# A change to a kernel

A Trainium2 kernel in raw Bass. Each change is traced through the code before it is run; then its result is given, and at the end why.

## The inputs

From the reference program:

~~~python
D_MODEL = 1024
BATCH = 1
SEQ = 128
DEPTH = 2
DEC_BATCH = 1
DEC_SEQ = 128
PAST_LEN = 128
F32 = jnp.float32
GRID_W = 64
HEAD_DIM = 64
HEADS_PER_GROUP = D_MODEL // (4 * HEAD_DIM)
MIX_WIDTH = 4 * HEADS_PER_GROUP * HEAD_DIM
WIN_HEADS = HEADS_PER_GROUP
WIN_KV_HEADS = WIN_HEADS // 2
WINDOW = 128
BLOCK = 128
DIFF_HEADS = HEADS_PER_GROUP
DIFF_HALF = HEAD_DIM // 2
MLA_HEADS = HEADS_PER_GROUP
MLA_Q_RANK = 3 * D_MODEL // 16
MLA_KV_RANK = D_MODEL // 8
MLA_NOPE = HEAD_DIM
MLA_ROPE = HEAD_DIM // 2
MLA_VDIM = HEAD_DIM
NA_HEADS = HEADS_PER_GROUP
NA_ROWS = 8
NA_COLS = 16
D_FF = ((8 * D_MODEL // 3 + 127) // 128) * 128
N_EXPERTS = 8
TOP_K = 2
D_FF_EXPERT = 7 * D_MODEL // 2
ROPE_THETA = 10000.0
EPS = 1e-6
NEG_INF = -1e30
DENSE_KEY_LIMIT = 2048
Q_BLOCK = 128
IN_WIDTH = sum(IN_SIZES)
kernel_name = 'hybrid_diffusion_parallel_heads_step'
~~~

The reference program's inputs, by name, type and shape:

~~~text
x_prompt: float32 [1, 128, 1024]
x_sample: float32 [1, 128, 1024]
cache_win_k: float32 [1, 2, 2, 128, 64]
cache_win_v: float32 [1, 2, 2, 128, 64]
cache_diff_k: float32 [1, 2, 4, 128, 64]
cache_diff_v: float32 [1, 2, 4, 128, 64]
cache_mla_ckv: float32 [1, 2, 128, 128]
cache_mla_kpe: float32 [1, 2, 128, 32]
cache_na_k: float32 [1, 2, 4, 128, 64]
cache_na_v: float32 [1, 2, 4, 128, 64]
c: float32 [1, 1024]
c_ctx: float32 [1024]
w_ada: float32 [2, 1024, 6144]
b_ada: float32 [2, 6144]
norm_mix_pre: float32 [2, 1024]
norm_mix_post: float32 [2, 1024]
norm_ffn_pre: float32 [2, 1024]
norm_ffn_post: float32 [2, 1024]
w_in: float32 [2, 1024, 2400]
w_o: float32 [2, 1024, 1024]
win_sink: float32 [2, 4]
diff_lq1: float32 [2, 32]
diff_lk1: float32 [2, 32]
diff_lq2: float32 [2, 32]
diff_lk2: float32 [2, 32]
diff_subln: float32 [2, 64]
mla_q_norm: float32 [2, 192]
mla_kv_norm: float32 [2, 128]
mla_wuq: float32 [2, 192, 384]
mla_wukv: float32 [2, 128, 512]
na_rpb: float32 [2, 4, 15, 31]
ffn_w_gate: float32 [1, 1024, 2816]
ffn_w_up: float32 [1, 1024, 2816]
ffn_w_down: float32 [1, 2816, 1024]
moe_router: float32 [1, 1024, 8]
moe_w_gate: float32 [1, 8, 1024, 3584]
moe_w_up: float32 [1, 8, 1024, 3584]
moe_w_down: float32 [1, 8, 3584, 1024]
~~~

## The kernel

This version passes the check below. Parts that the changes do not touch are left out, as marked.

~~~python
import math
from contextlib import ExitStack
import numpy as np
import concourse.bass as bass
from concourse import mybir
F32 = mybir.dt.float32
F32R = mybir.dt.float32r
I32 = mybir.dt.int32
ALU = mybir.AluOpType
ACT = mybir.ActivationFunctionType
AX = mybir.AxisListType.X
P = 128
D = 1024
KT = D // P
DEPTH = 2
EPS = 1e-6
GRID_W = 64
HD = 64
NA_COLS = 16
RPB_R, RPB_C = 15, 31
IN_W = 2400
# ... lines 22 to 26 left out
NRAW = 6
NSPL = 2
WIN_N = 480
NWIN = IN_W // WIN_N
# ... lines 31 to 33 left out
QA, KA, VA, QB, KB, VB, CQ, CKV, KPE, QD, KD, VD = 0, 256, 384, 512, 768, 1024, 1280, 1472, 1600, 1632, 1888, 2144
C_ID, C_UP, C_ONE, C_IOTA, C_ANTI, C_MASK = 0, 128, 256, 384, 512, 640
C_COS64, C_SIN64, C_COS32, C_SIN32, C_REV8, C_NEGH, C_SEL = 768, 832, 896, 928, 960, 968, 970
C_N = C_SEL + 2
KEYS = {"A": 0, "B0": 1, "B1": 2, "D": 3, "C": 5, "rope": 7}
QZ = {"A": 0, "D": 1, "C": 2, "B0": 3, "B1": 4, "rope": 5}
O_COL = {"A": 0, "B0": 256, "B1": 384, "C": 512, "D": 768}
K_WK, K_DK, K_NK, K_CKV, K_KPE, K_N = 0, 128, 384, 640, 768, 800
# ... lines 42 to 49 stand in the diff
    i = np.arange(P)
    c[:, C_ID:C_ID + P] = np.eye(P)
    c[:, C_UP:C_UP + P] = i[:, None] < i[None, :]
# ... lines 53 to 72 left out
def stream():
    units = []
    for l in range(DEPTH):
        if l == 0:
            units += [("ada", 0, n) for n in (4, 5, 6, 7, 0, 1, 2, 3)]
            units += [("win", 0, n) for n in range(2 * NWIN)]
        else:
# ... lines 80 to 90 stand in the diff
STREAM = stream()
ADA = [u for u in STREAM if u[0] == "ada"]
SPLIT = [u for u in STREAM if u[0] != "ada"]
AT = {u: r for r, u in enumerate(STREAM)}
FFN_R, FFN_U = AT["ffn", 0, 0], SPLIT.index(("ffn", 0, 0))
MOE_R, MOE_U = len(STREAM), len(SPLIT)
SECTIONS = [(l, k) for l in range(DEPTH) for k in (1, 0, 2, 3, 4, 5)]
CHUNKS = [(l, 2 * k + i) for l, k in SECTIONS for i in range(2)]
# ... lines 99 to 102 left out
SECTIONS = [(l, k) for l in range(DEPTH) for k in (1, 0, 2, 3, 4, 5)]
CHUNKS = [(l, 2 * k + i) for l, k in SECTIONS for i in range(2)]
# ... lines 105 to 112 left out
def wo_u(l, j):
    return SPLIT.index(("wo", l, 0)) + 2 * j
# ... lines 115 to 118 left out
def bcast_row(src, l, n, parts=P):
    return bass.AP(tensor=src.tensor, offset=l * n, ap=[[0, parts], [1, n]])
def program(nc, ins, outs):
# ... lines 122 to 125 left out
    with ExitStack() as ctx:
# ... lines 127 to 133 left out
        REGION = 11904
        region_at = nc.sbuf_base
        region = sb("region", [P, REGION])
        def region_r(name, o, shape):
            return nc.alloc_sbuf_tensor_at(name, shape, F32R, offset=region_at + 4 * o)
        y_hi, y_lo = region_r("y_hi", 5120, [P, D]), region_r("y_lo", 9216, [P, D])
        back = region_r("back", 8704, [P, 2, P])
# ... lines 141 to 147 stand in the diff
        mod = sb("mod", [P, DEPTH, 6, KT, 2])
        mtmp = sb("mtmp", [P, KT, 2])
        bcol = sb("bcol", [P, DEPTH, 6, KT])
        gcol = sb("gcol", [P, 4, DEPTH, KT])
        stat = sb("stat", [P, 144])
        par = sb("par", [P, R_N])
        small = sb("small", [P, 256])
# ... lines 155 to 166 left out
        proj = [region[:, s * IN_W:(s + 1) * IN_W] for s in range(2)]
# ... lines 168 to 170 left out
        v_mla = [region[:, o2 + 256 * s:o2 + 256 + 512 * s] for s in range(2)]
        bm = region[:, o2 + 768:o2 + 1280]
        vcache = region[:, o2 + 1280:o2 + 1280 + V_ALL]
        o3 = o2 + 1280 + V_ALL
# ... lines 175 to 181 stand in the diff
        hT = [region[:, D * s:D * (s + 1)] for s in range(2)]
        hrow = [region[:, 2048 + D * s:2048 + D * (s + 1)] for s in range(2)]
        sil = region[:, 4096:4608]
        hid = region[:, 4608:5120]
# ... lines 186 to 192 left out
        kp4 = [xn[:, 0, 384:512], xn[:, 1, 0:128], xn[:, 1, 128:256]]
# ... lines 194 to 201 left out
        ps = ctx.enter_context(nc.psum_tensor("ps", [P, 8, 512], F32))
        def ident(n=P):
            return cst[0:n, C_ID:C_ID + n]
        def h_of(l, which):
            return hT if which else hTn
        raw_in = [sem(f"raw_in{i}") for i in range(NRAW)]
# ... lines 208 to 211 left out
        in_layer = [sem("in_layer0"), sem("in_layer1")]
# ... lines 213 to 215 left out
        ada_used, row_evac, mod_ready, diag_ready = sem("ada_unit_used"), sem("row_evac"), sem("mod_ready"), sem("gate_diag_ready")
        nsq, nrs, nxn, nT, nh, nhi, nlo = (sem(n) for n in ("norm_sq", "norm_rstd", "norm_rows", "norm_T", "norm_h", "norm_hi", "norm_lo"))
        win_evac = [sem("win_evac0"), sem("win_evac1")]
        roped, kp4_ready = sem("roped"), [sem("kp4_ready0"), sem("kp4_ready1")]
        csq, crs = sem("c_sq"), sem("c_rstd")
        cnorm = sem("c_norm")
        m_done = sem("moe_done")
        qr_ready = sem("qr_ready")
        prep_mm = [sem("prep_mm0"), sem("prep_mm1")]
        prep_evac = [sem("prep_evac0"), sem("prep_evac1")]
        scores, sm_bias, probs_ready, pT, pt_evac, o_mm, o_evac = (sem(n) for n in ("scores", "softmax_bias", "probs_ready", "probs_T", "probs_T_evac", "o_mm", "o_evac"))
        sink_d, sink_e = sem("sink_arg"), sem("sink_exp")
        lam_s, lam_e = sem("lam_sums"), sem("lam_exp")
        dsq, drs, o_ready, oT, o_hi, o_lo = (sem(n) for n in ("diff_sq", "diff_rstd", "o_ready", "o_T", "o_hi", "o_lo"))
# ... lines 230 to 235 left out
        out_ctx = [sem("out_ctx0"), sem("out_ctx1")]
        out_x = sem("out_x")
        pool_step, act_step, dve_step = sem("pool_step"), sem("act_step"), sem("dve_step")
# ... lines 239 to 247 stand in the diff
            return P * (1 + s)
        def prep_copies(s, step, b):
            nk, k = nk_of(s), keys[s]
            def halves(i, src):
                return [(qz[64 * g:64 * g + 64, s, i, g:4:2, :],
                         ps[64 * g:64 * g + 64, b, src:src + 256].rearrange("p (r q) -> p r q", r=2)) for g in range(2)]
            def quarters(i):
                return [(qz[32 * j:32 * j + 32, s, i, j, :], ps[32 * j:32 * j + 32, b, 0:P]) for j in range(4)]
            def blocks(n, count=1):
                return k[:, KEYS[n] * nk:(KEYS[n] + count) * nk]
            def pairs(n, src, nks):
                return (blocks(n, 2).rearrange("p (r k) -> p r k", r=2)[:, :, nks:nks + src.shape[2]], src)
            if step == "A":
                return halves(QZ["A"], 0) + [(blocks("A"), ps[:, b, 256:256 + nk])]
            if step in ("B0", "B1"):
                return quarters(QZ[step]) + [(blocks(step), ps[:, b, P:P + nk])]
            if step == "D":
                return halves(QZ["D"], 0) + [pairs("D", ps[:, b, 256:512].rearrange("p (r k) -> p r k", r=2), 0)]
            if step == "Dc":
# ... lines 267 to 279 stand in the diff
            if j:
                return [(proj[s][:, o:o + WIN_N], src[:, 0:WIN_N])]
            return [(proj[s][:, 0:256].rearrange("p (r g d) -> p r g d", r=2, g=2),
# ... lines 283 to 304 left out
        def _(sp):
            def slot_free(r):
# ... lines 307 to 309 left out
                if before is None:
                    sp.wait_ge(lo_done, r - NRAW - MOE_R + MOE_U + 1)
# ... lines 312 to 423 left out
        def _(pool):
            steps = [0]
            def link(i):
                steps[0] += 1
                i.then_inc(pool_step, 1)
                pool.wait_ge(pool_step, steps[0])
            pool.dma_start(rows_c[0:8, :], c_ctx.rearrange("(k n) -> k n", k=KT)).then_inc(in_c, 16)
            pool.dma_start(rows_c[8:16, :], c_lat[0].rearrange("(k n) -> k n", k=KT)).then_inc(in_c, 16)
            pool.dma_start(cst[:, :], consts).then_inc(in_cst, 16)
# ... lines 433 to 449 left out
            def post(l, which):
                for s in range(2):
                    q = 4 * l + 2 * which + s
                    pool.wait_ge(psq, q + 1)
                    o = 24 + 3 * q
                    rstd(stat[:, o + 2:o + 3], stat[:, o + 1:o + 2], stat[:, o:o + 1], D, prs)
# ... lines 456 to 463 stand in the diff
                                 (kcache[:, K_NK:K_NK + 256], cnk), (vcache[:, V_W:V_W + 128], cwv),
                                 (vcache[:, V_D:V_D + 256], cdv), (vcache[:, V_N:V_N + 256], cnv)):
                    pool.dma_start(dst.rearrange("p (h d) -> p h d", d=HD),
                                   src[0, l].rearrange("h t d -> t h d")).then_inc(q, 16)
                pool.dma_start(kcache[:, K_CKV:K_CKV + 128], cckv[0, l]).then_inc(q, 16)
                pool.dma_start(kcache[:, K_KPE:K_KPE + 32], ckpe[0, l]).then_inc(q, 16)
                for i in range(2):
                    src = wuq_d[l, 96 * i:96 * i + 96, :].rearrange("p (h d) -> p h d", h=4)
                    o = 384 * i
                    pool.dma_start(wuq[0:96, o:o + 256].rearrange("p (h d) -> p h d", h=4), src[:, :, 0:HD]).then_inc(q, 16)
                    pool.dma_start(wuq[0:96, o + 256:o + 384].rearrange("p (h d) -> p h d", h=4), src[:, :, HD:96]).then_inc(q, 16)
                src = wukv_d[l].rearrange("p (h d) -> p h d", h=4)
                pool.dma_start(wukv[:, 0:256].rearrange("p (h d) -> p h d", h=4), src[:, :, 0:HD]).then_inc(q, 16)
                pool.dma_start(wukv[:, 256:512].rearrange("p (h d) -> p h d", h=4), src[:, :, HD:P]).then_inc(q, 16)
                for o, n, v in ((R_SINK, 4, win_sink), (R_LAM, 32, lq1), (R_LAM + 32, 32, lk1), (R_LAM + 64, 32, lq2),
                                (R_LAM + 96, 32, lk2), (R_SUB, 64, subln), (R_QN, QR, q_norm), (R_KVN, P, kv_norm)):
                    pool.dma_start(par[:, o:o + n], bcast_row(v, l, n)).then_inc(q, 16)
# ... lines 481 to 486 left out
            def context_outputs(l):
                pool.wait_ge(win_evac[0], NWIN * (l + 1))
                for o, n, dst in ((KA, 2, nwk), (VA, 2, nwv), (KB, 4, ndk), (VB, 4, ndv), (KD, 4, nnk), (VD, 4, nnv)):
                    pool.dma_start(dst[0, l].rearrange("h t d -> t h d"),
                                   proj[0][:, o:o + n * HD].rearrange("p (h d) -> p h d", d=HD)).then_inc(out_ctx[l], 16)
                pool.dma_start(nkpe[0, l], proj[0][:, KPE:KPE + 32]).then_inc(out_ctx[l], 16)
                pool.wait_ge(cnorm, 2 * l + 1)
                pool.dma_start(nckv[0, l], proj[0][:, CKV:CKV + P]).then_inc(out_ctx[l], 16)
# ... lines 495 to 524 left out
        def _(act):
# ... lines 526 to 534 left out
            def split_to(end):
                for u in range(split[0], end):
                    hi(0, u)
                split[0] = max(split[0], end)
            steps = [0]
            def link(i):
                steps[0] += 1
                i.then_inc(act_step, 1)
                act.wait_ge(act_step, steps[0])
            act.wait_ge(in_c, 32)
            act.activation(rows_s, rows_c, ACT.Silu).then_inc(cond_silu, 1)
            def rows(l, c):
                q = CHUNKS.index((l, c))
                if c % 2 == 0 and q >= 4:
                    act.wait_ge(col_T, q // 2 - 1)
                act.wait_ge(ada_used, 2 * q + 2)
                act.activation(mrow[:, q // 2 % 2, 512 * (c % 2):512 * (c % 2) + 512], row_ps(q), ACT.Copy).then_inc(row_evac, 1)
            def norm_rows(l, which):
                for s in range(2):
                    q = 4 * l + 2 * which + s
                    if q < 2:
                        act.wait_ge(in_x[s], 16)
                    else:
                        act.wait_ge(x_upd, q - 1)
                    act.activation(xn[:, s, :], x[:, s, :], ACT.Square, accum_out=stat[:, 3 * q:3 * q + 1]).then_inc(nsq, 1)
                for s in range(2):
                    q = 4 * l + 2 * which + s
                    act.wait_ge(nrs, q + 1)
                    act.activation(xn[:, s, :], x[:, s, :], ACT.Copy, scale=stat[:, 3 * q + 2:3 * q + 3]).then_inc(nxn, 1)
# ... lines 564 to 566 left out
                    act.activation(x_hi[:, s, :], h_of(l, which)[s], ACT.Copy).then_inc(nhi, 1)
            def prep(l, k):
# ... lines 569 to 575 stand in the diff
                it, s = ITEMS[i // 2], i % 2
                act.wait_ge(sm_bias, 10 * l + i + 1)
                nk = nk_of(s)
                biased = it == "D" and s == 1
                for h in range(4):
                    src = probs[:, s, h, 0:nk] if biased else score_view(s)[:, h, :]
# ... lines 582 to 587 left out
            def post_sq(l, which):
                for s in range(2):
                    q = 4 * l + 2 * which + s
                    if q < 6:
                        act.wait_ge(used, y_end(l, which))
                        src, dst = ps[:, 2 + 2 * s:4 + 2 * s, :], junk.rearrange("p (a b) -> p a b", a=2)
                    else:
                        src, dst = acc[s], junk
                    if s:
                        act.wait_ge(psq, q)
                    act.activation(dst, src, ACT.Square, accum_out=stat[:, 24 + 3 * q:25 + 3 * q]).then_inc(psq, 1)
            def gate_rows(l, which, s):
                q = 4 * l + 2 * which + s
                act.wait_ge(gb, q + 1)
                act.activation(xn[:, s, :].rearrange("p (a b) -> p a b", a=2), ps[:, 0:2, :], ACT.Copy).then_inc(gbs, 1)
# ... lines 603 to 682 left out
            for l in range(DEPTH):
# ... lines 684 to 692 left out
                for j in range(NWIN):
# ... lines 694 to 697 left out
                    last.then_inc(win_evac[0], 1)
                act.wait_ge(win_evac[0], NWIN * (l + 1))
                for s in range(2):
                    if s:
                        act.wait_ge(win_evac[1], NWIN * (l + 1))
                    o, r = 192 * s, 48 + 6 * (2 * l + s)
                    act.activation(xn[:, 0, o:o + QR], proj[s][:, CQ:CQ + QR], ACT.Square, accum_out=stat[:, r:r + 1])
                    act.activation(otmp[:, 128 * s:128 * s + P], proj[s][:, CKV:CKV + P], ACT.Square,
                                   accum_out=stat[:, r + 1:r + 2]).then_inc(csq, 1)
# ... lines 707 to 738 stand in the diff
                if l == 0:
                    ffn()
# ... lines 741 to 754 left out
        def _(dve):
            steps, split = [0], [0]
            def link(i):
                steps[0] += 1
                i.then_inc(dve_step, 1)
                dve.wait_ge(dve_step, steps[0])
            def lo(t, c):
# ... lines 762 to 765 left out
                dve.tensor_sub(split_lo(c, n), raw[:, raw_of(c) % NRAW, n], split_hi(c, n)).then_inc(lo_done, 1)
            def split_to(end):
                for u in range(split[0], end):
                    lo(0, u)
                split[0] = max(split[0], end)
            def b2(v, n):
                return v.unsqueeze(2).to_broadcast([P, v.shape[1], n])
# ... lines 773 to 780 left out
            def section(l, k):
# ... lines 782 to 784 left out
                src = col_ps(l, k).rearrange("p (k s) -> p k s", s=2)
# ... lines 786 to 793 left out
            def diagonals(l, which):
                for s in range(2):
                    g = mod[:, l, 3 * which + 2, :, s]
                    dve.tensor_tensor(gdiag(4 * l + 2 * which + s).rearrange("p (k n) -> p k n", k=KT),
                                      cst[:, C_ID:C_ID + P].unsqueeze(1).to_broadcast([P, KT, P]), b2(g, P),
                                      ALU.mult).then_inc(diag_ready, 1)
            def norm_cols(l, which):
# ... lines 801 to 811 left out
                for s in range(2):
                    dve.tensor_tensor(h[s], h[s], b2(mod[:, l, 3 * which, :, s], P), ALU.add).then_inc(nh, 1)
# ... lines 814 to 818 left out
            def rope(v, g, w):
# ... lines 820 to 826 left out
                for a in range(2):
                    for h in range(2):
                        dve.tensor_tensor(t4[:, :, a, h, :], v4[:, :, a, 1 - h, :],
                                          sin[:, a, h, :].unsqueeze(1).to_broadcast([P, g, w // 4]), ALU.mult)
# ... lines 831 to 837 stand in the diff
                if step == "BM":
                    mask = cst[:, C_MASK:C_MASK + P].unsqueeze(1).to_broadcast([P, 4, P])
                    dve.tensor_tensor(bm.rearrange("p (h k) -> p h k", h=4), ps[:, b, :].rearrange("p (h k) -> p h k", h=4),
                                      mask, ALU.add).then_inc(prep_evac[1], 1)
                    return
                for dst, src in prep_copies(1, step, b):
                    last = dve.tensor_copy(dst, src)
                last.then_inc(prep_evac[1], 1)
                if step == "C2":
                    dve.wait_ge(prep_evac[1], np_(1) * l + k + 1)
                    rope_small(small[:, P:2 * P]).then_inc(qr_ready, 1)
# ... lines 849 to 860 left out
            def soft_pre(l, i):
# ... lines 862 to 866 left out
                if it == "D" and s == 1:
# ... lines 868 to 872 left out
                    dve.tensor_scalar(nb, mx, -1.0, None, ALU.mult).then_inc(sm_bias, 1)
                    return
                link(dve.tensor_reduce(mx, v, AX, ALU.max))
                if it != "A":
                    dve.tensor_scalar(nb, mx, -sc, None, ALU.mult).then_inc(sm_bias, 1)
# ... lines 878 to 880 left out
                dve.tensor_scalar(nb, sm[:, s, 24:28], -1.0, None, ALU.mult).then_inc(sm_bias, 1)
                dve.tensor_sub(sm[:, s, 12:16], sink, sm[:, s, 24:28]).then_inc(sink_d, 1)
            def soft_T(l, i):
# ... lines 884 to 887 left out
                last.then_inc(pt_evac, 1)
# ... lines 889 to 891 left out
                link(dve.reciprocal(sm[:, s, 20:24], sm[:, s, 8:12]))
            def soft_out(l, i):
# ... lines 894 to 900 stand in the diff
                                      ALU.mult).then_inc(o_evac, 1)
                    return
                t = otmp[:, :].rearrange("p (h m d) -> p h m d", h=2, m=2)
                dve.tensor_tensor(otmp[:, :].rearrange("p (h d) -> p h d", h=4), o, r, ALU.mult).then_inc(o_evac, 1)
                dve.wait_ge(o_evac, n)
# ... lines 906 to 908 left out
                if it == "B1":
                    o4 = xn[:, s, 256:512]
                    link(dve.tensor_mul(otmp[:, :], o4, o4))
                    st = 72 + 12 * (2 * l + s)
                    dve.tensor_reduce(stat[:, st:st + 4], otmp[:, :].rearrange("p (h d) -> p h d", h=4), AX,
                                      ALU.add).then_inc(dsq, 1)
            def residual(l, which):
                for s in range(2):
# ... lines 917 to 923 left out
                    dve.tensor_add(x[:, s, :], x[:, s, :], xn[:, s, :]).then_inc(x_upd, 1)
# ... lines 925 to 1054 left out
            for l in range(DEPTH):
# ... lines 1056 to 1063 left out
                for j in range(NWIN):
# ... lines 1065 to 1068 left out
                    last.then_inc(win_evac[1], 1)
                dve.wait_ge(win_evac[1], NWIN * (l + 1))
                dve.wait_ge(in_layer[l], N_LAYER)
# ... lines 1072 to 1076 left out
                dve.tensor_copy(kp4[1].rearrange("p (h d) -> p h d", h=4),
                                proj[1][:, KPE:KPE + 32].unsqueeze(1).to_broadcast([P, 4, 32])).then_inc(roped, 1)
                dve.tensor_copy(kp4[2].rearrange("p (h d) -> p h d", h=4),
                                kcache[:, K_KPE:K_KPE + 32].unsqueeze(1).to_broadcast([P, 4, 32])).then_inc(kp4_ready[1], 1)
                for s in range(2):
# ... lines 1082 to 1087 left out
                    last.then_inc(cnorm, 1)
                dve.wait_ge(cnorm, 2 * l + 2)
                for i in range(2):
                    o = R_LAM + 64 * i
# ... lines 1092 to 1121 stand in the diff
                                   x_hi[:, s, :].rearrange("p (a b) -> p a b", a=2)).then_inc(o_lo, 1)
# ... lines 1123 to 1128 stand in the diff
                    section(0, 5)
                    diagonals(0, 1)
                    ffn()
# ... lines 1132 to 1138 left out
                moe(1)
            diagonals(1, 1)
            dve.memset(rt[:, 10, :], 0.0).then_inc(m_done, 1)
# ... lines 1142 to 1150 stand in the diff
                pe.wait_ge(lo_done, 6 * t + (c + 1))
                for out, xh, xl, w, start, stop in tiles:
                    last = pe.matmul(out, xh, split_lo(c, w), start=False, stop=stop, skip_group_check=True)
                last.then_inc(used, 1)
            def xcols(s, k):
                return x_hi[:, s, P * k:P * k + P], x_lo[:, s, P * k:P * k + P]
# ... lines 1157 to 1171 stand in the diff
                if n:
                    pe.wait_ge(mod_ready, n)
                for kt in range(KT):
                    last = pe.transpose(col_ps(l, k)[:, 2 * kt:2 * kt + 2], mrow[:, n % 2, P * kt:P * kt + P], ident(2))
                last.then_inc(col_T, 1)
            def cols(k, n):
                return slice(n * k, n * k + n)
# ... lines 1179 to 1187 left out
            def gates(l, which, s):
                q = 4 * l + 2 * which + s
                pe.wait_ge(diag_ready, q + 1)
                if s:
                    pe.wait_ge(gbs, q)
# ... lines 1193 to 1277 stand in the diff
                    last = pe.matmul(v[:, h, :], qz[:, s, QZ[it], m, :], keys[s][:, k:k + nk], start=True, stop=it != "C")
                    if it == "C":
                        k = nk * KEYS["rope"]
                        last = pe.matmul(v[:, h, :], qz[:, s, QZ["rope"], h, :], keys[s][:, k:k + nk], start=False, stop=True)
                last.then_inc(scores, 1)
            def item_T(l, i):
                n = 10 * l + i
# ... lines 1285 to 1297 stand in the diff
                              vcache[:, V_W + HD * (h // 2):V_W + HD * (h // 2) + HD])
                    elif it == "D":
                        vs = (proj[s][:, VD + HD * h:VD + HD * h + HD], vcache[:, V_N + HD * h:V_N + HD * h + HD])
                    elif it == "C":
                        vs = [v_mla[s][:, cols(4 * kb + h, HD)] for kb in range(1 + s)]
                    else:
# ... lines 1304 to 1348 stand in the diff
                    products(t, c, [(ps[:, 6 + s, 256 * up:256 * up + 256], *xcols(s, k), cols(k, 256), k == 0, k == KT - 1)
                                    for s in range(2) for k in range(KT)])
                def hidden_T(f):
# ... lines 1352 to 1478 left out
            for l in range(DEPTH):
                if l == 0:
# ... lines 1481 to 1485 left out
                    pe.transpose(ps[:, 4, 128:224], rows_b, ident(96)).then_inc(init_T, 1)
# ... lines 1487 to 1503 left out
                for j in range(NWIN):
                    if j >= 2:
                        for s in range(2):
                            pe.wait_ge(win_evac[s], NWIN * l + j - 1)
                    for h in range(2):
                        products(0, win_u(l, j) + h,
                                 [(ps[:, 2 + 2 * (j % 2) + s, 0:WIN_N], *xcols(s, 4 * h + k), cols(k, WIN_N),
# ... lines 1511 to 1520 stand in the diff
                    pe.wait_ge(mod_ready, 6)
                    dense()
                    pe.wait_ge(f_lo, NFF)
# ... lines 1524 to 1553 left out
~~~

## The check

Each version is built for the chip and then run in the instruction-level simulator with its race detector on. The run must end, and the outputs must be finite and agree with the reference within bounds. A version can fail by a data race, a semaphore race, a deadlock, NaN or inf, wrong values, a read of memory that it has not written, or a refusal by the build. The simulator fills memory that was never written with NaN and refuses most reads of bytes that still belong to an earlier tile. The race detector takes semaphore waits and drains, with what follows from them, as order. Queue order serves between TensorE's matmuls and transposes, except in the row-tile case below; on another engine it does not order a compute instruction's write after an earlier compute instruction's read, whatever the distance. It also counts as data races, when nothing orders them, two engines on one PSUM bank and 32-partition quadrant, reads included; two matmuls from different row tiles of one tiling mode into one bank and quadrant; and two Pool instructions in which different Q7 cores both read or both write the same 16 partitions, the cores being counted from each operand's start partition. A wait on an engine's compute instruction covers its earlier compute instructions. Most reads of SBUF or PSUM bytes last written under another tensor's name are refused, padding included.

## Change 1, to the kernel above

~~~diff
--- before.py
+++ after.py
@@ -42,8 +42,11 @@
 V_W, V_D, V_N, V_ALL = 0, 128, 384, 640
 R_SINK, R_LAM, R_SUB, R_QN, R_KVN, R_N = 0, 4, 132, 196, 388, 516
 ITEMS = ["A", "B0", "B1", "D", "C"]
-PREP = [["A", "B0", "B1", "D", "C1", "C2", "C3", "C4", "C5"],
-        ["A", "B0", "B1", "D", "C1", "C2", "C3", "C4", "C5", "Dc", "BM"]]
+FIRST = [["A", "B0", "B1", "D", "K", "C1"], ["A", "B0", "B1", "D", "Dc", "K", "BM", "C1"]]
+LATER = ["C2", "C3", "C4", "C5"]
+PREP = [FIRST[0] + LATER, FIRST[1] + LATER]
+PREP_BANK = [{"A": 0, "B0": 2, "B1": 4, "D": 0, "K": 2, "C1": 4},
+             {"A": 1, "B0": 3, "B1": 5, "D": 1, "Dc": 3, "K": 5, "BM": 1, "C1": 3}]
 SCALE = {"A": HD ** -0.5, "B0": 32 ** -0.5, "B1": 32 ** -0.5, "D": HD ** -0.5, "C": 96 ** -0.5}
 def constants():
     c = np.zeros((P, C_N), np.float32)
@@ -80,11 +83,11 @@
             units += [("win", 1, 0), ("win", 1, 1)]
             units += [("ada", 1, n) for n in (4, 5, 6, 7, 0, 1, 2, 3)]
             units += [("win", 1, n) for n in range(2, 2 * NWIN)]
-        units += [("ada", l, n) for n in range(8, 15)]
+        units += [("ada", l, n) for n in range(8, 16)]
         units += [("wo", l, 0), ("wo", l, 1)]
-        units += [("ada", l, n) for n in range(15, 20)]
+        units += [("ada", l, n) for n in (16, 17)]
         units += [("wo", l, 2), ("wo", l, 3)]
-        units += [("ada", l, n) for n in range(20, 24)]
+        units += [("ada", l, n) for n in range(18, 24)]
         if l == 0:
             units += [("ffn", 0, n) for n in range(3 * NFF)]
     return units
@@ -141,7 +144,9 @@
         cst = sb("cst", [P, C_N])
         x = sb("x", [P, 2, D])
         xn = sb("xn", [P, 2, D])
+        x_hi_at = nc.sbuf_base
         x_hi = sb("x_hi", [P, 2, D], F32R)
+        probs = nc.alloc_sbuf_tensor_at("probs", [P, 2, 4, 256], F32, offset=x_hi_at)
         x_lo = sb("x_lo", [P, 2, D], F32R)
         cond = sb("cond", [P, KT, 2])
         mrow = sb("mrow", [2, 2, D])
@@ -175,7 +180,6 @@
         kcache = region[:, o3:o3 + K_N]
         wuq = region[:, o3 + K_N:o3 + K_N + 768]
         wukv = region[:, o3 + K_N + 768:o3 + K_N + 1280]
-        probs = region[:, o3:o3 + 2048].rearrange("p (s h k) -> p s h k", s=2, h=4)
         assert o3 + K_N + 1280 <= REGION, o3 + K_N + 1280
         pt_sb = [proj[1][:, QB:QB + 512], proj[1][:, QD:QD + 512]]
         ct = [xn[:, s, 512:1024] for s in range(2)]
@@ -239,9 +243,9 @@
         NOUT = 8 * 16
         N_LAYER = (6 + 2 + 6 + 8 + 4) * 16
         def row_ps(q):
-            return ps[0:2, 7 - q % 2, :]
+            return ps[0:2, 7 if 4 <= CHUNKS[q][1] < 10 else 7 - q % 2, :]
         def col_ps(l, k):
-            return ps[:, 3 if k in (2, 3) else 5, 0:16]
+            return ps[:, 1 if k in (2, 3) else 5, 0:16]
         def np_(s):
             return len(PREP[s])
         def nk_of(s):
@@ -267,13 +271,19 @@
                 return [pairs("D", ps[:, b, 0:256].rearrange("p (r k) -> p r k", r=2), P)]
             if step == "C1":
                 return [(ct[s][0:96, 0:256], ps[0:96, b, 0:256]), (ct[s][:, 256:256 + nk], ps[:, b, 256:256 + nk])]
+            if step == "K":
+                return [(blocks("rope"), ps[:, b, 0:nk])]
             if step == "C2":
                 return [(small[:, P * s:P * s + P], ps[:, b, 256:384])] + halves(QZ["C"], 0)
             if step == "C3":
                 return [pairs("C", ps[:, b, :].rearrange("p (r k) -> p r k", r=2)[:, :, 0:nk], 0)]
             if step == "C4":
                 return [(v_mla[s][:, 0:2 * nk], ps[:, b, 0:2 * nk])]
-            return quarters(QZ["rope"]) + [(blocks("rope"), ps[:, b, P:P + nk])]
+            return quarters(QZ["rope"])
+        def prep_bank(s, k):
+            return PREP_BANK[s][PREP[s][k]] if k < len(FIRST[s]) else 6
+        def out_view(s):
+            return ps[:, 3, 256 * s:256 * s + 256]
         def proj_copies(s, j):
             src = ps[:, 2 + 2 * (j % 2) + s, :]
             o = WIN_N * j
@@ -456,8 +466,7 @@
             def layer_loads(l):
                 q = in_layer[l]
                 if l:
-                    pool.wait_ge(o_ready, 2)
-                    pool.wait_ge(pt_evac, 10)
+                    pool.wait_ge(o_evac, 10)
                 else:
                     pool.wait_ge(init_cols, 1)
                 for dst, src in ((kcache[:, K_WK:K_WK + 128], cwk), (kcache[:, K_DK:K_DK + 256], cdk),
@@ -569,7 +578,7 @@
                 act.wait_ge(prep_mm[0], np_(0) * l + k + 1)
                 if l == 0 and k == 0:
                     act.wait_ge(qz_zero, 1)
-                for dst, src in prep_copies(0, PREP[0][k], 2 * (k % 3)):
+                for dst, src in prep_copies(0, PREP[0][k], prep_bank(0, k)):
                     last = act.activation(dst, src, ACT.Copy)
                 last.then_inc(prep_evac[0], 1)
             def exps(l, i):
@@ -707,32 +716,39 @@
                     if s == 0:
                         act.activation(kp4[0].rearrange("p (h d) -> p h d", h=4),
                                        proj[0][:, KPE:KPE + 32].unsqueeze(1).to_broadcast([P, 4, 32]), ACT.Copy).then_inc(kp4_ready[0], 1)
+                for k in range(len(FIRST[0])):
+                    prep(l, k)
+                    if k == 3:
+                        rows(l, 4)
                 act.wait_ge(lam_s, l + 1)
                 act.activation(lam[:, 2:4], lam[:, 0:2], ACT.Exp).then_inc(lam_e, 1)
-                for k in range(np_(0)):
-                    prep(l, k)
-                    if k == 6:
-                        rows(l, 4)
                 rows(l, 5)
                 for i in range(10):
+                    if i == 8:
+                        rows(l, 7)
                     exps(l, i)
-                    if i in (3, 7):
-                        rows(l, 6 + i // 4)
+                    if i in (0, 2, 4, 6):
+                        prep(l, len(FIRST[0]) + i // 2)
+                    if i == 4:
+                        rows(l, 6)
                     if i in (6, 8):
                         split_to(wo_u(l, 0) + i // 2 - 2)
-                rows(l, 8)
-                for s in range(2):
+                for s in range(2):
+                    if s:
+                        rows(l, 8)
                     act.wait_ge(oT, 2 * l + s + 1)
                     act.activation(x_hi[:, s, :].rearrange("p (a b) -> p a b", a=2), ps[:, 4 * s:4 * s + 2, :],
                                    ACT.Copy).then_inc(o_hi, 1)
-                rows(l, 9)
                 split_to(wo_u(l, 1) + 1)
                 gate_rows(l, 0, 0)
                 split_to(wo_u(l, 2))
                 post_sq(l, 0)
                 gate_rows(l, 0, 1)
+                rows(l, 9)
+                if l == 0:
+                    split_to(FFN_U + 2)
+                norm_rows(l, 1)
                 rows(l, 10)
-                norm_rows(l, 1)
                 if l == 0:
                     norm_hi(l, 1)
                 rows(l, 11)
@@ -831,7 +847,7 @@
                 link(dve.tensor_tensor(t1.rearrange("p (g w) -> p g w", g=g), v.rearrange("p (g w) -> p g w", g=g), cos, ALU.mult))
                 return dve.tensor_tensor(v, t1, t2, ALU.add)
             def prep(l, k):
-                step, b = PREP[1][k], 2 * (k % 3) + 1
+                step, b = PREP[1][k], prep_bank(1, k)
                 dve.wait_ge(prep_mm[1], np_(1) * l + k + 1)
                 if l == 0 and k == 0:
                     dve.wait_ge(qz_zero, 1)
@@ -894,7 +910,7 @@
                 it, s = ITEMS[i // 2], i % 2
                 n = 10 * l + i + 1
                 dve.wait_ge(o_mm, n)
-                o = ps[:, 2 + 2 * s, 0:256].rearrange("p (h d) -> p h d", h=4)
+                o = out_view(s).rearrange("p (h d) -> p h d", h=4)
                 r = b2(sm[:, s, 20:24], HD)
                 if it not in ("B0", "B1"):
                     dve.tensor_tensor(xn[:, s, O_COL[it]:O_COL[it] + 256].rearrange("p (h d) -> p h d", h=4), o, r,
@@ -1092,30 +1108,33 @@
                     last = dve.tensor_tensor_reduce(out=xn[:, 1, 512 + 32 * i:544 + 32 * i], in0=par[:, o:o + 32], in1=par[:, o + 32:o + 64],
                                                     scale=1.0, scalar=0.0, op0=ALU.mult, op1=ALU.add, accum_out=lam[:, i:i + 1])
                 last.then_inc(lam_s, 1)
+                for k in range(len(FIRST[1])):
+                    prep(l, k)
                 dve.wait_ge(lam_e, l + 1)
                 link(dve.scalar_tensor_tensor(out=lam[:, 4:5], in0=lam[:, 3:4], scalar=-lam_init, in1=lam[:, 2:3],
                                               op0=ALU.add, op1=ALU.subtract))
                 link(dve.tensor_scalar(par[:, R_SUB:R_SUB + 64], par[:, R_SUB:R_SUB + 64], 1.0 - lam_init, None, ALU.mult))
-                for k in range(np_(1)):
-                    prep(l, k)
                 soft_pre(l, 0)
                 for i in range(10):
                     if i + 1 < 10:
                         soft_pre(l, i + 1)
                     soft_T(l, i)
-                    if i in (6, 8):
-                        split_to(wo_u(l, 0) + i // 2 - 2)
+                    if i in (1, 3, 5, 7):
+                        prep(l, len(FIRST[1]) + i // 2)
                     if i in (2, 8):
                         section(l, 2 + i // 8)
                     soft_out(l, i)
-                for s in range(2):
-                    n = 2 * l + s
-                    dve.wait_ge(drs, n + 1)
-                    o4 = xn[:, s, 256:512].rearrange("p (h d) -> p h d", h=4)
-                    st = 80 + 12 * n
-                    link(dve.tensor_tensor(o4, o4, b2(stat[:, st:st + 4], HD), ALU.mult))
-                    dve.tensor_tensor(o4, o4, par[:, R_SUB:R_SUB + 64].unsqueeze(1).to_broadcast([P, 4, HD]),
-                                      ALU.mult).then_inc(o_ready, 1)
+                    if i in (6, 7):
+                        s = i - 6
+                        n = 2 * l + s
+                        dve.wait_ge(drs, n + 1)
+                        o4 = xn[:, s, 256:512].rearrange("p (h d) -> p h d", h=4)
+                        st = 80 + 12 * n
+                        link(dve.tensor_tensor(o4, o4, b2(stat[:, st:st + 4], HD), ALU.mult))
+                        dve.tensor_tensor(o4, o4, par[:, R_SUB:R_SUB + 64].unsqueeze(1).to_broadcast([P, 4, HD]),
+                                          ALU.mult).then_inc(o_ready, 1)
+                    if i in (6, 8):
+                        split_to(wo_u(l, 0) + i // 2 - 2)
                 for s in range(2):
                     dve.wait_ge(o_hi, 2 * l + s + 1)
                     dve.tensor_sub(x_lo[:, s, :].rearrange("p (a b) -> p a b", a=2), ps[:, 4 * s:4 * s + 2, :],
@@ -1123,6 +1142,8 @@
                 diagonals(l, 0)
                 split_to(wo_u(l, 2))
                 residual(l, 0)
+                if l == 0:
+                    split_to(FFN_U + 2)
                 section(l, 4)
                 norm_cols(l, 1)
                 if l == 0:
@@ -1142,9 +1163,11 @@
             residual(1, 1)
         @block.tensor
         def _(pe):
-            def products(t, c, tiles):
+            def products(t, c, tiles, ready=None):
                 pe.wait_ge(hi_done, 6 * t + (c + 1))
-                for out, xh, xl, w, start, stop in tiles:
+                for i, (out, xh, xl, w, start, stop) in enumerate(tiles):
+                    if ready is not None and 2 * i == len(tiles):
+                        ready(1)
                     pe.matmul(out, xh, split_hi(c, w), start=start, stop=False, skip_group_check=True)
                     last = pe.matmul(out, xl, split_hi(c, w), start=False, stop=False, skip_group_check=True)
                 last.then_inc(hi_used, 1)
@@ -1157,15 +1180,17 @@
             pe.wait_ge(in_cst, 16)
             pe.wait_ge(cond_silu, 1)
             pe.transpose(ps[:, 6, 0:16], rows_s, ident(16)).then_inc(cond_T, 1)
-            def ada(l, n):
+            def ada(l, n, part=None):
                 r, h, q = AT["ada", l, n], n % 2, CHUNKS.index((l, n // 2))
-                if h == 0 and q >= 2:
-                    pe.wait_ge(row_evac, q - 1)
-                pe.wait_ge(raw_in[r % NRAW], 16 * (r // NRAW + 1))
-                for kt in range(4):
+                if part != 1:
+                    if h == 0 and q >= 2:
+                        pe.wait_ge(row_evac, q if 4 <= n // 2 < 10 else q - 1)
+                    pe.wait_ge(raw_in[r % NRAW], 16 * (r // NRAW + 1))
+                for kt in range(4) if part is None else range(2 * part, 2 * part + 2):
                     last = pe.matmul(row_ps(q), cond[:, 4 * h + kt, :], raw[:, r % NRAW, 512 * kt:512 * kt + 512],
                                      start=h == 0 and kt == 0, stop=h == 1 and kt == 3)
-                last.then_inc(ada_used, 1)
+                if part != 0:
+                    last.then_inc(ada_used, 1)
             def columns(l, k):
                 n = SECTIONS.index((l, k))
                 pe.wait_ge(row_evac, 2 * n + 2)
@@ -1193,85 +1218,85 @@
                 for h in range(2):
                     last = pe.matmul(ps[:, h, :], cst[:, C_ONE:C_ONE + P], gdiag(q)[:, cols(h, 512)], start=True, stop=True)
                 last.then_inc(gb, 1)
-            def prep(l, k):
-                for s in range(2):
-                    if k >= np_(s):
-                        continue
-                    step, b, nk = PREP[s][k], 2 * (k % 3) + s, nk_of(s)
-                    pj = proj[s]
-                    if k >= 3:
-                        pe.wait_ge(prep_evac[s], np_(s) * l + k - 2)
-                    elif k == 0:
-                        pe.wait_ge(win_evac[s], NWIN * (l + 1))
-                        if s:
-                            pe.wait_ge(roped, l + 1)
-                            pe.wait_ge(in_layer[l], N_LAYER)
-                    o = ps[:, b, :]
-                    def T(c, src, n=P):
-                        return pe.transpose(o[0:n, cols(c, P)], src, ident())
-                    if step == "A":
-                        T(0, pj[:, QA:QA + P])
-                        T(1, pj[:, QA + P:QA + 2 * P])
-                        last = T(2, pj[:, KA:KA + P])
-                        if s:
-                            last = T(3, kcache[:, K_WK:K_WK + P])
-                    elif step in ("B0", "B1"):
-                        h = P * int(step[1])
-                        T(0, pj[:, QB + h:QB + h + P])
-                        last = T(1, pj[:, KB + h:KB + h + P])
-                        if s:
-                            last = T(2, kcache[:, K_DK + h:K_DK + h + P])
-                    elif step == "D":
-                        for r in range(2):
-                            T(r, pj[:, QD + P * r:QD + P * r + P])
-                            last = T(2 + r, pj[:, KD + P * r:KD + P * r + P])
-                    elif step == "Dc":
-                        for r in range(2):
-                            last = T(r, kcache[:, K_NK + P * r:K_NK + P * r + P])
-                    elif step == "C1":
-                        pe.wait_ge(cnorm, 2 * l + s + 1)
-                        for r in range(2):
-                            T(r, pj[:, CQ + 96 * r:CQ + 96 * r + 96], 96)
-                        last = T(2, pj[:, CKV:CKV + P])
-                        if s:
-                            last = T(3, kcache[:, K_CKV:K_CKV + P])
-                    elif step == "C2":
-                        pe.wait_ge(prep_evac[s], np_(s) * l + k)
+            prep_last = {}
+            def prep(l, s, k):
+                step, b, nk = PREP[s][k], prep_bank(s, k), nk_of(s)
+                if b in prep_last:
+                    t, n = prep_last[b]
+                    pe.wait_ge(prep_evac[t], n)
+                prep_last[b] = (s, np_(s) * l + k + 1)
+                if k == 0:
+                    pe.wait_ge(win_evac[s], NWIN * (l + 1))
+                    if s:
+                        pe.wait_ge(roped, l + 1)
                         pe.wait_ge(in_layer[l], N_LAYER)
-                        for r in range(3):
-                            for i in range(2):
-                                cq = ct[s][0:96, cols(i, P)]
-                                if r < 2:
-                                    last = pe.matmul(o[:, cols(r, P)], wuq[0:96, 384 * i + P * r:384 * i + P * r + P], cq, start=i == 0, stop=i == 1)
-                                else:
-                                    last = pe.matmul(o[:, cols(2, P)], cq, wuq[0:96, 384 * i + 256:384 * i + 384], start=i == 0, stop=i == 1)
-                    elif step in ("C3", "C4"):
-                        for r in range(2):
-                            if step == "C3":
-                                last = pe.matmul(o[:, 256 * r:256 * r + nk], wukv[:, cols(r, P)], ct[s][:, 256:256 + nk],
-                                                 start=True, stop=True)
-                            elif r <= s:
-                                last = pe.matmul(o[:, cols(r, 256)], ct[s][:, 256 + P * r:384 + P * r], wukv[:, 256:512],
-                                                 start=True, stop=True)
-                    elif step == "C5":
-                        pe.wait_ge(kp4_ready[s], l + 1)
-                        if s:
-                            pe.wait_ge(qr_ready, l + 1)
-                        T(0, small[:, P * s:P * s + P])
-                        last = T(1, kp4[s])
-                        if s:
-                            last = T(2, kp4[2])
-                    else:
-                        last = pe.matmul(o, cst[:, C_ANTI:C_ANTI + P], bm, start=True, stop=True)
-                    last.then_inc(prep_mm[s], 1)
+                pj = proj[s]
+                o = ps[:, b, :]
+                def T(c, src, n=P):
+                    return pe.transpose(o[0:n, cols(c, P)], src, ident())
+                if step == "A":
+                    T(0, pj[:, QA:QA + P])
+                    T(1, pj[:, QA + P:QA + 2 * P])
+                    last = T(2, pj[:, KA:KA + P])
+                    if s:
+                        last = T(3, kcache[:, K_WK:K_WK + P])
+                elif step in ("B0", "B1"):
+                    h = P * int(step[1])
+                    T(0, pj[:, QB + h:QB + h + P])
+                    last = T(1, pj[:, KB + h:KB + h + P])
+                    if s:
+                        last = T(2, kcache[:, K_DK + h:K_DK + h + P])
+                elif step == "D":
+                    for r in range(2):
+                        T(r, pj[:, QD + P * r:QD + P * r + P])
+                        last = T(2 + r, pj[:, KD + P * r:KD + P * r + P])
+                elif step == "Dc":
+                    for r in range(2):
+                        last = T(r, kcache[:, K_NK + P * r:K_NK + P * r + P])
+                elif step == "C1":
+                    pe.wait_ge(cnorm, 2 * l + s + 1)
+                    for r in range(2):
+                        T(r, pj[:, CQ + 96 * r:CQ + 96 * r + 96], 96)
+                    last = T(2, pj[:, CKV:CKV + P])
+                    if s:
+                        last = T(3, kcache[:, K_CKV:K_CKV + P])
+                elif step == "C2":
+                    pe.wait_ge(in_layer[l], N_LAYER)
+                    for r in range(3):
+                        for i in range(2):
+                            cq = ct[s][0:96, cols(i, P)]
+                            if r < 2:
+                                last = pe.matmul(o[:, cols(r, P)], wuq[0:96, 384 * i + P * r:384 * i + P * r + P], cq, start=i == 0, stop=i == 1)
+                            else:
+                                last = pe.matmul(o[:, cols(2, P)], cq, wuq[0:96, 384 * i + 256:384 * i + 384], start=i == 0, stop=i == 1)
+                elif step in ("C3", "C4"):
+                    for r in range(2):
+                        if step == "C3":
+                            last = pe.matmul(o[:, 256 * r:256 * r + nk], wukv[:, cols(r, P)], ct[s][:, 256:256 + nk],
+                                             start=True, stop=True)
+                        elif r <= s:
+                            last = pe.matmul(o[:, cols(r, 256)], ct[s][:, 256 + P * r:384 + P * r], wukv[:, 256:512],
+                                             start=True, stop=True)
+                elif step == "K":
+                    pe.wait_ge(kp4_ready[s], l + 1)
+                    last = T(0, kp4[s])
+                    if s:
+                        last = T(1, kp4[2])
+                elif step == "C5":
+                    if s:
+                        pe.wait_ge(qr_ready, l + 1)
+                    last = T(0, small[:, P * s:P * s + P])
+                else:
+                    last = pe.matmul(o, cst[:, C_ANTI:C_ANTI + P], bm, start=True, stop=True)
+                last.then_inc(prep_mm[s], 1)
             def item_scores(l, i):
                 it, s = ITEMS[i // 2], i % 2
                 nk, v = nk_of(s), score_view(s)
-                if i < 2:
+                if i == 0:
                     for t in range(2):
-                        pe.wait_ge(prep_evac[t], np_(t) * (l + 1))
-                else:
-                    pe.wait_ge(o_evac, 10 * l + i - 1)
+                        pe.wait_ge(prep_evac[t], np_(t) * l + len(FIRST[t]))
+                if i >= 8:
+                    pe.wait_ge(prep_evac[s], np_(s) * (l + 1))
                 for h in range(4):
                     m = 2 * (h % 2) + h // 2 if it == "A" else h
                     k = nk * (KEYS[it] + (h // 2 if it in ("C", "D") else 0))
@@ -1285,13 +1310,18 @@
                 pe.wait_ge(probs_ready, n + 1)
                 if n:
                     pe.wait_ge(pt_evac, n)
+                if i in (3, 9):
+                    pe.wait_ge(mod_ready, SECTIONS.index((l, 2 + i // 9)) + 1)
                 for kb in range(1 + i % 2):
                     for h in range(4):
                         last = pe.transpose(ps[:, kb, cols(h, P)], probs[:, i % 2, h, cols(kb, P)], ident())
                 last.then_inc(pT, 1)
             def item_out(l, i):
                 it, s = ITEMS[i // 2], i % 2
-                pe.wait_ge(pt_evac, 10 * l + i + 1)
+                n = 10 * l + i
+                pe.wait_ge(pt_evac, n + 1)
+                if n:
+                    pe.wait_ge(o_evac, n)
                 for h in range(4):
                     if it == "A":
                         vs = (proj[s][:, VA + HD * (h // 2):VA + HD * (h // 2) + HD],
@@ -1304,45 +1334,53 @@
                         g = 2 * int(it[1]) + h // 2
                         vs = (proj[s][:, VB + HD * g:VB + HD * g + HD], vcache[:, V_D + HD * g:V_D + HD * g + HD])
                     for kb in range(1 + s):
-                        last = pe.matmul(ps[:, 2 + 2 * s, cols(h, HD)], pt_sb[kb][:, cols(h, P)], vs[kb],
+                        last = pe.matmul(out_view(s)[:, cols(h, HD)], pt_sb[kb][:, cols(h, P)], vs[kb],
                                          start=kb == 0, stop=kb == s)
                 last.then_inc(o_mm, 1)
             def attention(l):
-                for k in range(np_(1)):
-                    prep(l, k)
-                    if k in (3, 5, 7, 9):
-                        ada(l, 8 + (k - 3) // 2)
+                ada(l, 8)
+                for k in range(3):
+                    prep(l, 0, k)
+                ada(l, 9)
+                for k in range(3, 5):
+                    prep(l, 0, k)
+                prep(l, 1, 0)
+                prep(l, 1, 1)
+                ada(l, 10)
+                for k in range(2, 7):
+                    prep(l, 1, k)
+                prep(l, 0, 5)
+                prep(l, 1, 7)
+                ada(l, 11)
                 item_scores(l, 0)
                 for i in range(10):
                     if i + 1 < 10:
                         item_scores(l, i + 1)
                     item_T(l, i)
-                    if i % 2 == 0:
-                        ada(l, 12 + i // 2)
-                    if i in (0, 8):
+                    if i < 8:
+                        prep(l, i % 2, len(FIRST[i % 2]) + i // 2)
+                    ada(l, 12 + i // 2, i % 2)
+                    if i in (2, 8):
                         columns(l, 2 + i // 8)
                     item_out(l, i)
-                ada(l, 17)
-                ada(l, 18)
             def out_projection(l):
                 for s in range(2):
                     pe.wait_ge(o_ready, 2 * l + s + 1)
-                    if s == 0:
-                        pe.wait_ge(pt_evac, 10 * (l + 1))
-                    else:
-                        pe.wait_ge(o_evac, 10 * (l + 1))
+                    pe.wait_ge(o_evac, 10 * l + 9 + s)
                     for k in range(KT):
                         last = pe.transpose(ps[:, 4 * s + k // 4, cols(k % 4, P)], xn[:, s, cols(k, P)], ident())
                     last.then_inc(oT, 1)
-                ada(l, 19)
-                pe.wait_ge(o_evac, 10 * (l + 1))
-                pe.wait_ge(o_hi, 2 * l + 2)
-                pe.wait_ge(o_lo, 2 * l + 2)
+                    if s == 0:
+                        ada(l, 17)
+                def ready(s):
+                    pe.wait_ge(o_hi, 2 * l + s + 1)
+                    pe.wait_ge(o_lo, 2 * l + s + 1)
+                ready(0)
                 for j in range(2):
                     for h in range(2):
                         tiles = [(ps[:, 2 + 2 * s + j, :], *xcols(s, 4 * h + k), cols(k, 512), h == 0 and k == 0, h == 1 and k == 3)
                                  for s in range(2) for k in range(4)]
-                        products(0, wo_u(l, j) + h, tiles)
+                        products(0, wo_u(l, j) + h, tiles, None if j or h else ready)
                     gates(l, 0, j)
             def dense():
                 def gate_up(t, c, up):
@@ -1511,10 +1549,11 @@
                                    h == 0 and k == 0, h == 1 and k == 3) for s in range(2) for k in range(4)])
                 attention(l)
                 out_projection(l)
-                for n in (20, 21, 22):
+                for n in (18, 19, 20, 21):
                     ada(l, n)
                 norm_T(l, 1)
                 columns(l, 4)
+                ada(l, 22)
                 ada(l, 23)
                 columns(l, 5)
                 if l == 0:
~~~

### Trace

1. Hunks in order.
- PREP is split into FIRST and LATER; PREP_BANK gives PSUM banks 0 to 5 to FIRST.
- `stream()` reorders ada units 15, 18 and 19 around the wo units.
- `probs` moves from `region` to the bytes of `x_hi`.
- `row_ps` puts chunks 4 to 9 all in bank 7, and `col_ps` for sections 2, 3 moves to bank 1.
- K is split out of C5; `prep_bank` gives 6 for LATER; `out_view` is bank 3.
- `layer_loads(1)` waits on `o_evac` 10.
- ACT and DVE interleave LATER preps, rows and the diff norm with the items.
- PE: `products` gains `ready`; `ada` gains `part` and a new `row_evac` wait; `prep` waits per bank; `item_scores` loses its `o_evac` wait; `item_T` gains `mod_ready`; `item_out` gains `o_evac`; `attention` and `out_projection` are reordered; units 18 to 23 follow.

2. `probs` over `x_hi`. Is the address right? `x_hi_at = nc.sbuf_base` is read just before `x_hi`, after `x` and `xn` of 8192 bytes each, the same form as `region_at`. Size is 2*4*256 = 2048 fp32 per partition, equal to `x_hi`. Half s of one is half s of the other. ACT's `x_hi[:, s]` write waits `oT`, which PE raises after `item_T(9)`, the last `probs` read. It rewrites all 1024 columns of s, so later reads find the `x_hi` name. The first `probs` write follows `scores`, raised by PE after the win products that read `x_hi`. This is ordered.

3. `item_scores` without `o_evac`. Item i overwrites the score bytes of item i-2. `score_view` is not shown, but it is unchanged. PE issued `item_T(i-2)` before, after `probs_ready`, so ACT's exps are done, and the DVE maximum precedes `sm_bias`, which exps awaited. For `probs` itself, exps(i) follows scores(i), which follows PE's `item_T(i-2)` read. The removed wait is replaced by these for the score and probability buffers.

4. Output bank 3. Both s share it, in different columns. `item_out` waits `o_evac` n, so item i's write starts after DVE read item i-1. Each head's group closes before the next `start=True`, so clearing the bank's bits harms no open sum.

5. FIRST banks. s=0 uses 0, 2, 4, 0, 2, 4; s=1 uses 1, 3, 5, 1, 3, 5, 1, 3. Each reuse waits through `prep_last`. Win products left s=0 in 2 and 4, s=1 in 3 and 5; the k = 0 waits on `win_evac[s]` cover them. `item_scores(0)` waits 6 and 8 evacuations (plus earlier layers). Items 8 and 9 wait for all of C.

6. Do xn overlays survive the later C steps? K reads `kp4` in FIRST, before item A writes columns 0:256. `ct[s]` columns 256:512 are xn 768:1024, written by D's `soft_out` at items 6, 7; PE's C4 ran at items 4, 5 and `o_mm` follows it. The lambda scratch in xn[:, 1, 512:576] precedes C1's copy through `prep_evac`, PE and `prep_mm`. All three close.

7. Columns in bank 1. At i = 2 and 8 `item_T` writes bank 0 only, and it waited for `pt_evac` of item 1 or 7. `item_T(3)` waits `mod_ready` 6l+3, `item_T(9)` waits 6l+4: SECTIONS index 2 or 3 plus one. DVE's section runs at its own i = 2 and 8, before the next `soft_T`, so no cycle forms.

8. Row bank 7. CHUNKS per layer is 2, 3, 0, 1, 4, 5, 6, 7, 8, 9, 10, 11, so chunk 4 has q = 12l+4 and chunk 9 has q = 12l+9. For chunks 4 to 9 the h = 0 unit waits `row_evac` ≥ q, meaning rows 0..q-1 are out. In layer 0: ada 8 waits 4, ada 10 waits 5 (rows 4 comes after ACT's prep 3, already fed), ada 12 waits 6, ada 14 waits 7 (ACT rows 6 at i = 4), ada 16 waits 8 (rows 7 before exps 8), ada 18 waits 9 (rows 8 before the s = 1 copy). Each is met without a cycle.

9. The exit from that range: chunk 10, unit `ada(l, 20)`. h = 0, q = 12l+10. `4 <= n // 2 < 10` is false for 10, so the wait is `row_evac` ≥ q-1 = 12l+9. That says indices up to 12l+8 (chunk 8) are evacuated, not chunk 9. Which bank? `row_ps(10)`: chunk 10 is outside the range, so 7 - 10 % 2 = 7. `row_ps(9)`: chunk 9 is inside, so 7. For l = 1, q = 22 gives 7 again. Two consecutive chunks share bank 7 while the wait is for alternating banks.

10. Does some other wait close it? PE runs `for n in (18, 19, 20, 21): ada(l, n)` with nothing between 19 and 20. `ada(20)` also waits `raw_in`. In the stream the unit six before 20 is ada 16 (16, 17, wo 2, wo 3, 18, 19, 20), so its slot does not depend on chunk 9's row. ACT's `rows(l, 9)` waits `ada_used` for unit 19, then reads `row_ps(9)`; it now sits after `gate_rows(l, 0, 1)`. PE's `gates(l, 0, 1)` comes before 18, and `gbs` from that second gate is not awaited before ada 20. So ada 20's `start=True` matmul writes partitions 0:2 of bank 7 with nothing ordering it after ACT's read. The Trainium skill's PSUM page says engines touching one bank and quadrant must be kept apart by semaphores; the chip does not arbitrate.

11. Could the simulator stop sooner? Chunk 11 (q = 12l+11) is in bank 6 and waits 12l+10. Bank 6's last C5 evacuation was awaited by items 8, 9. `layer_loads(1)` on `o_evac` 10 follows DVE's `par` reads at i = 6, 7 and PE's weight reads through `o_mm`. The out-projection transposes of s = 0 use banks 0, 1 after `o_evac` 9, which follows `soft_T(8)`; `soft_T(9)` reads `ps` banks 0, 1 for item 9. DVE's `soft_out(8)` comes before `soft_T(9)`, and `out_projection` s = 0 waits `10 * l + 9` only. Does anything cover `soft_T(9)`? `item_out(9)` on PE waited `pt_evac` 10l+10 beforehand, so that read is done. No cycle or illegal operand appears.

12. Ranking: the bank 7 conflict between `ada(l, 20)` and `rows(l, 9)` lacks order on every schedule and arises in layer 0 already. Overwritten modulation values would be its consequence, but the unordered pair is met first. The forecast is a data race in PSUM.

Verdict before the run: it fails with a data race (chance of passing: 4 in 100).

### Result

The version failed with a data race.

~~~text
PsumBankConflict: PSUM bank conflict (core 0): Activation READ(ps) and the earlier PE WRITE(ps) both use PSUM bank 7, partitions 0-31, and nothing orders them: the earlier instruction is PE instruction #722 and engine Activation is only synchronized with PE instructions through #714.
Prior Instruction I-4581 :  PE Matmult out=[dt.float32@ps_set+3584:[[4096, 2], [1, 512]]] in=[dt.float32@raw_set+11776:[[12288, 128], [1, 512]], dt.float32@cond_set+14:[[16, 128], [1, 2]]] start_tensor_calc=False stop_tensor_calc=True tile_size=(128, 32) tile_position=(0, 0)  update:S[ada_unit_used]++1
Current Instruction I-1095 : ACT Activation wait:S[ada_unit_used]>=20 out=[dt.float32@mrow_set+512:[[2048, 2], [1, 512]]] in=[dt.float32@ps_set+3584:[[4096, 2], [1, 512]], 0, 1, 0] func=ActivationFunctionType.Copy  update:S[row_evac]++1
~~~

## Why change 1 failed

Another version passed the same check. Against the failing version:

~~~diff
--- before.py
+++ after.py
@@ -242,8 +242,10 @@
         pool_step, act_step, dve_step = sem("pool_step"), sem("act_step"), sem("dve_step")
         NOUT = 8 * 16
         N_LAYER = (6 + 2 + 6 + 8 + 4) * 16
+        def row_bank(q):
+            return 7 if 4 <= CHUNKS[q][1] < 10 else 7 - q % 2
         def row_ps(q):
-            return ps[0:2, 7 if 4 <= CHUNKS[q][1] < 10 else 7 - q % 2, :]
+            return ps[0:2, row_bank(q), :]
         def col_ps(l, k):
             return ps[:, 1 if k in (2, 3) else 5, 0:16]
         def np_(s):
@@ -1183,8 +1185,9 @@
             def ada(l, n, part=None):
                 r, h, q = AT["ada", l, n], n % 2, CHUNKS.index((l, n // 2))
                 if part != 1:
-                    if h == 0 and q >= 2:
-                        pe.wait_ge(row_evac, q if 4 <= n // 2 < 10 else q - 1)
+                    same = [i for i in range(q) if row_bank(i) == row_bank(q)]
+                    if h == 0 and same:
+                        pe.wait_ge(row_evac, same[-1] + 1)
                     pe.wait_ge(raw_in[r % NRAW], 16 * (r // NRAW + 1))
                 for kt in range(4) if part is None else range(2 * part, 2 * part + 2):
                     last = pe.matmul(row_ps(q), cond[:, 4 * h + kt, :], raw[:, r % NRAW, 512 * kt:512 * kt + 512],
~~~

The message is about chunk 9 of layer 0. The ACT read waits `ada_unit_used`>=20, which is `2 * q + 2` with q = 9, and it writes `mrow_set+512`, so it is `rows(0, 9)`. The PE write uses `cond_set+14` (h = 1, kt = 3) and raw slot 5. `("ada", 0, 21)` has stream position 35, and 35 % 6 = 5, so instruction #722 is most likely the last matmul of `ada(0, 21)`, eight matmuls after #714.

The changed `row_ps` puts q = 9 in bank 7, because chunk 9 is inside `4 <= CHUNKS[q][1] < 10`. It puts q = 10 there too, by `7 - q % 2`. `ada(l, 20)` has `n // 2` = 10, so it waits only for `q - 1` = 9 evacuations. Those cover q = 0 to 8, but not 9. PE therefore fills bank 7 while `rows(0, 9)`, now after `gate_rows(l, 0, 1)`, may not have read it. Before the change, strict alternation between banks 7 and 6 made `q - 1` enough.

The repair waits for `same[-1] + 1`, where `same` holds the earlier chunks of that bank. That is 10 for q = 10, which cures the fault. A chip would be harmed: the PSUM page says the bank is not arbitrated. Even without an overlap in time, ada 20's `start=True` matmul can overwrite chunk 9 before it is copied.

The trace in hindsight. The forecast was right. Steps 9 and 10 decided it: q = 9 and q = 10 share bank 7, and the wait is 9 where 10 evacuations are needed. Recounted, step 8's waits of 4 to 9, step 10's position six before ada 20 (34 - 6 = 28, ada 16) and step 7's `mod_ready` values hold. Step 10 names ada 20's first matmul, while the message most likely names ada 21's last; it is the same missing wait. Step 3 rests on `score_view`, whose lines are left out. The passing version keeps the `probs` overlay, the shared output bank 3 and the moved columns, so the doubts about them are settled for the check; on a chip they were not run.

To carry over. When a change gives some members of a rotating PSUM buffer a fixed bank, recount the reuse wait at the entry and the exit of that range. The exit chunk's wait must cover the last earlier user of its own bank, not follow from the chunk's own range.
